# A change to a kernel

A Trainium2 kernel in Tile. Each change is traced through the code before it is run; then its result is given, and at the end why.

## The inputs

From the reference program:

~~~python
D_MODEL = 2048
BATCH = 1
SEQ = 256
DEPTH = 1
HEAD_DIM = 128
N_HEADS_DSA = 8
N_HEADS_MOBA = 8
KV_LATENT = 256
IDX_HEADS = 16
IDX_DIM = 64
DSA_TOPK_MAX = 256
MOBA_BLOCK = 256
MOBA_TOPK_MAX = 3
N_MEM = 256
N_HEADS_MEM = 4
D_FF = -(-8 * D_MODEL // (3 * 256)) * 256
ATTN_Q_BLOCK = 128
MOBA_Q_BLOCK = 64
DSA_WIDTH = N_HEADS_DSA * HEAD_DIM
MOBA_WIDTH = N_HEADS_MOBA * HEAD_DIM
MEM_WIDTH = N_HEADS_MEM * HEAD_DIM
SPLIT_SIZES = (DSA_WIDTH, KV_LATENT, IDX_HEADS * IDX_DIM, IDX_DIM, IDX_HEADS,
               MOBA_WIDTH, MOBA_WIDTH, MOBA_WIDTH, D_MODEL, D_MODEL)
IN_WIDTH = sum(SPLIT_SIZES)
ALPHA = (2.0 * DEPTH) ** 0.25
BETA = (8.0 * DEPTH) ** -0.25
LN_EPS = 1e-5
CHUNK = 64
Q_BLOCK = 128
N_HEADS = 4
BRANCH_W = N_HEADS * HEAD_DIM
N_BRANCH = 3
LEFT_CHUNKS = 8
BAND = (LEFT_CHUNKS + 1) * CHUNK
MAX_REL = 128
N_REL = 2 * MAX_REL + 1
QKVG_COLS = N_BRANCH * 4 * BRANCH_W
IN_COLS = QKVG_COLS + N_HEADS + N_BRANCH * D_MODEL
EPS = 1e-6
NEG = -1e30
def setup_inputs(seed=0):
    out = dict(first_inputs(seed))
    for name, value in second_inputs(seed + 1).items():
        if name != "x":
            out[name + "_2"] = value
    return out
def setup_inputs(seed=0):
    import zlib
    import numpy as np
    out = dict(_drawn_inputs(seed))
    spreads = {}
    factors = {'b_gate': 8.0,
     'kv_norm_g': 8.0,
     'idx_k_norm_g': 8.0,
     'idx_k_norm_b': 8.0,
     'norm_g_2': 7.067,
     'b_f_2': 64.0,
     'b_gate_2': 8.0,
     'qk_norm_g_2': 8.0}
    for name, (base, spread) in spreads.items():
        noise = np.random.default_rng([zlib.crc32(name.encode()), seed]).standard_normal(out[name].shape)
        drawn = base * np.exp(spread * noise) if base else spread * noise
        out[name] = __import__('jax').numpy.asarray(drawn.astype(out[name].dtype))
    for name, factor in factors.items():
        out[name] = (out[name] * factor).astype(out[name].dtype)
    return out
~~~

## The kernel

This version passes the check below. Parts that the changes do not touch are left out, as marked.

~~~python
import numpy as np
from contextlib import ExitStack
import concourse.bass as bass
import concourse.tile as tile
from concourse import mybir
from concourse.masks import make_identity
F32 = mybir.dt.float32
F32R = mybir.dt.float32r
AF = mybir.ActivationFunctionType
OP = mybir.AluOpType
AX = mybir.AxisListType
PSUM = bass.MemoryType.PSUM
S = 256
D = 2048
D_FF = 5632
ALPHA = 2.0 ** 0.25
LN_EPS = 1e-5
EPS = 1e-6
NEG = -1e30
FLOOR = -3.0e38
TAKEN = -3.3e38
SCALE = 128.0 ** -0.5
N_U = 25
N_W = 6
N_R = 6
TAIL = 8
HEAD = 8
V_CUT = 2
PLAN = (0, 3, 1, 4, 2, 5, 6, 7)
FAST = (0, 1, 2)
FFN_GROUPS = ((0, 3), (3, 6), (6, 9), (9, 11))
C_QD, C_KV, C_QI, C_KI, C_WI, C_QM, C_KM, C_VM, C_GA, C_GB = (
    0, 1024, 1280, 2304, 2368, 2384, 3408, 4432, 5456, 7504)
def build(ctx, tc, nc, a):
    def pool(name, bufs, space=None):
        return ctx.enter_context(tc.tile_pool(name=name, bufs=bufs, **({"space": space} if space else {})))
    const = pool("const", 1)
    units = pool("units", N_U)
    raws = pool("raws", N_R)
    his = pool("his", N_W)
    los = pool("los", N_W)
    tmps = pool("tmps", 6)
    bbs = pool("bbs", 3)
    smalls = pool("smalls", 24)
    stat = pool("stat", 4)
    hi1s = pool("hi1s", 2)
    lo1s = pool("lo1s", 2)
    ps_g = pool("ps_g", 4, PSUM)
    ps_m = pool("ps_m", 4, PSUM)
    def unit(shape, dtype=F32, name="u"):
        return units.tile(shape, dtype, name=name, tag="u")
    def tmp(shape, name="tmp"):
        return tmps.tile(shape, F32, name=name, tag="tmp")
    def small(shape, name="sm"):
        return smalls.tile(shape, F32, name=name, tag="sm")
    def tok(tt):
        return slice(tt * 128, (tt + 1) * 128)
    ident = const.tile([128, 128], F32, name="ident")
    make_identity(nc, ident)
    eps5 = const.tile([128, 1], F32, name="eps5")
    nc.vector.memset(eps5, LN_EPS)
    eps6 = const.tile([128, 1], F32, name="eps6")
    nc.vector.memset(eps6, EPS)
    dist1 = const.tile([128, 256], F32, name="dist1")
    nc.gpsimd.iota(dist1, pattern=[[1, 256]], base=-128, channel_multiplier=-1,
                   allow_small_or_imprecise_dtypes=True)
    dist = [dist1[:, 128:], dist1]
    def later(name, fill, strictly=0, tt=1):
        m = const.tile([128, 128 * (tt + 1)], F32, name=name)
        nc.gpsimd.memset(m, 0.0)
        nc.gpsimd.affine_select(out=m, in_=m, compare_op=OP.is_ge, fill=fill, base=128 * tt - strictly,
                                pattern=[[-1, 128 * (tt + 1)]], channel_multiplier=1)
        return m
    c1, s1 = later("causal", NEG), later("strict", NEG, 1)
    causal, strict = [c1[:, 128:], c1], [s1[:, 128:], s1]
    def bcast_load(t, row_ap, n):
        nc.gpsimd.dma_start(t, bass.AP(tensor=row_ap.tensor, offset=row_ap.offset, ap=[[0, 128], [1, n]]))
    def bias_tile(row_ap):
        t = bbs.tile([128, 512], F32, name="bb", tag="bb")
        bcast_load(t, row_ap, 512)
        return t
    def split(src, hi, lo):
        nc.scalar.copy(hi, src)
        nc.vector.tensor_sub(lo, src, hi.bitcast(F32))
    def load_w(chunk_ap, kn, n, pieces=1):
        parts = []
        for k0 in range(0, kn, 2):
            raw = raws.tile([128, 2, n], F32, name="raw", tag="raw")
            for i in range(pieces):
                q = slice(2 * i // pieces, 2 * (i + 1) // pieces)
                nc.sync.dma_start(raw[:, q, :], chunk_ap[:, k0 + q.start:k0 + q.stop, :])
            hi = his.tile([128, 2, n], F32R, name="hi", tag="hi")
            lo = los.tile([128, 2, n], F32R, name="lo", tag="lo")
# ... lines 94 to 98 left out
    def mm3(ps, act, w, tt, first, last):
        ah, al = act
        wh, wl = w
        nc.tensor.matmul(ps, ah[:, tok(tt)], wh, start=first, stop=False)
        nc.tensor.matmul(ps, ah[:, tok(tt)], wl, start=False, stop=False)
        nc.tensor.matmul(ps, al[:, tok(tt)], wh, start=False, stop=last)
    def gemm_panels(panels, n=512, head=0, tail=0):
        items = [(p, k) for p, (_, acts, _) in enumerate(panels) for k in range(len(acts))]
        cut = len(items) - tail
        groups = ([items[:head]] if head else []) + [[i] for i in items[head:cut]] + ([items[cut:]] if tail else [])
        pss, w = {}, {}
        for g in groups:
            for p, k in g:
                if (p, k) not in w:
                    ap = panels[p][0]
                    for i, part in enumerate(load_w(ap[k // 4].rearrange("p (k n) -> p k n", n=n), 4, n)):
                        w[p, k + i] = part
            for tt in range(2):
                for p, k in g:
                    _, acts, evac = panels[p]
                    if tt == 0 and (p, k) == (0, 4):
                        flush()
                    if (p, tt) not in pss:
                        pss[p, tt] = ps_g.tile([128, 512], F32, name="ps_g", tag="ps_g")[:, :n]
                    last = k == len(acts) - 1
                    mm3(pss[p, tt], acts[k], w[p, k], tt, k == 0, last)
                    if tt and k % 2:
                        spare()
                    if last:
                        evac(tt, pss[p, tt])
    def gemm(w_ap, acts, evac, n=512, **kw):
        gemm_panels([(w_ap, acts, evac)], n, **kw)
    def sums_of(pr, q):
        full = tmps.tile([128, 2, 256], F32, name="sfull", tag="tmp")
        nc.vector.tensor_add(full, pr[0][:, 2 * q:2 * q + 2, :].bitcast(F32), pr[1][:, 2 * q:2 * q + 2, :].bitcast(F32))
        z = tmps.tile([128, 4, 128], F32, name="ssum", tag="tmp")
        a11, a21 = full[:, 0, tok(0)], full[:, 0, tok(1)]
        a12, a22 = full[:, 1, tok(0)], full[:, 1, tok(1)]
        nc.vector.tensor_sub(z[:, 0, :], a21, a22)
        nc.vector.tensor_sub(z[:, 1, :], z[:, 0, :], a11)
        nc.vector.tensor_sub(z[:, 2, :], a11, a21)
        nc.vector.tensor_add(z[:, 3, :], a12, z[:, 1, :])
        u = unit([128, 2, 4, 128], F32R, "sums")
        split(z, u[:, 0], u[:, 1])
        return [(u[:, 0, i, :], u[:, 1, i, :]) for i in range(4)]
    idle_q = []
    def spare(n=1):
        while idle_q and n:
            idle_q.pop(0)()
            n -= 1
    later_q = []
    def flush():
        while later_q:
            later_q.pop(0)()
    def sums_later(sums, prs):
        def one(i):
            sums[i] = sums_of(prs[i // 2], i % 2)
        return [lambda i=i: one(i) for i in FAST]
    def mm3s(ps, act, w, first, last):
        (ah, al), (wh, wl) = act, w
        nc.tensor.matmul(ps, ah, wh, start=first, stop=False)
        nc.tensor.matmul(ps, ah, wl, start=False, stop=False)
        nc.tensor.matmul(ps, al, wh, start=False, stop=last)
    def duo(w0, w1, evacs, acts, sums, plan=PLAN, dest=None):
        n = 512
        aps = [w0, w1]
        P = [[ps_g.tile([128, n], F32, name="ps_g", tag="ps_g") for _ in range(2)] for _ in range(2)]
# ... lines 166 to 170 left out
        N = {}
        def at(i, k, tt):
            h, l = acts[2 * i + k]
            return h[:, tok(tt)], l[:, tok(tt)]
        def block(p, i, k):
            j = 2 * i + k
            return aps[p][j // 4].rearrange("p (k n) -> p k n", n=n)[:, j % 4, :]
        def into(tt, p, act, w):
            used[tt][p] += 1
            mm3s(P[tt][p], act, w, used[tt][p] == 1, used[tt][p] == total[tt][p])
        def raw_tile():
            return raws.tile([128, 2, n], F32, name="raw", tag="raw")
        def two(src):
            h = his.tile([128, 2, n], F32R, name="hi", tag="hi")
            l = los.tile([128, 2, n], F32R, name="lo", tag="lo")
            split(src, h, l)
            return (h[:, 0, :], l[:, 0, :]), (h[:, 1, :], l[:, 1, :])
        def seven(i):
# ... lines 189 to 198 left out
            h = hi1s.tile([128, n], F32R, name="hi1", tag="hi1")
            l = lo1s.tile([128, n], F32R, name="lo1", tag="lo1")
# ... lines 201 to 203 left out
            if not N:
                for m in ("1", "5", "7", "6"):
                    N[m] = ps_m.tile([128, n], F32, name="ps_m", tag="ps_m")
# ... lines 207 to 229 left out
        def combine():
            e = dest or [unit([128, 2, n], F32, "add") for _ in range(2)]
            for tt in range(2):
                for p in range(2):
                    add[tt, p] = e[p][:, tt, :]
            nc.scalar.copy(add[0, 0], N["1"])
            nc.vector.tensor_add(add[1, 0], add[0, 0], N["6"])
            nc.vector.tensor_sub(add[0, 1], N["5"], add[1, 0])
            nc.vector.tensor_add(add[1, 0], add[1, 0], N["7"])
            nc.vector.tensor_sub(add[1, 1], N["5"], add[1, 0])
        def finish(tt, p):
            if add:
                nc.vector.tensor_add(add[tt, p], add[tt, p], P[tt][p])
                evacs[p](tt, add[tt, p])
            else:
                evacs[p](tt, P[tt][p])
        rest, flushed = list(plan), False
        while rest:
            i = rest.pop(0)
            if i in sums:
                seven(i)
                if i == fast[-1]:
                    combine()
                    flush()
                    flushed = True
            elif len(rest) <= 1:
                eight([i] + rest)
                rest = []
            else:
                eight([i])
                if not fast and not flushed:
                    flush()
                    flushed = True
        return
    def acts_of(pairs):
        return [(h[:, i, :], l[:, i, :]) for h, l in pairs for i in range(4)]
    def pair(name):
        return (unit([128, 4, 256], F32R, name + "h"), unit([128, 4, 256], F32R, name + "l"))
    def transpose4(src):
        pt = ps_m.tile([128, 4, 128], F32, name="ps_t", tag="ps_m")
        for i in range(4):
            nc.tensor.transpose(pt[:, i, :], src[:, i * 128:(i + 1) * 128], ident)
        return pt
    def to_pair(src, pr, tt):
        pt = transpose4(src)
        split(pt, pr[0][:, :, tok(tt)], pr[1][:, :, tok(tt)])
    def to_unit(src, u, tt):
        nc.scalar.copy(u[:, :, tok(tt)], transpose4(src))
    def load_T(ap4, c, name, pieces=1, after=None, queue=None):
        u = unit([128, 4, 256], F32, name + "raw")
        src = ap4[c].rearrange("p (k t) -> p k t", t=256)
        pr = pair(name)
        for i in range(pieces):
            q = slice(4 * i // pieces, 4 * (i + 1) // pieces)
            (queue or nc.sync).dma_start(u[:, q, :], src[:, q, :])
            n = max(pieces, 2) // pieces
            for h in range(n):
# ... lines 287 to 291 left out
    def rsqrt(out, var, eps):
        nc.scalar.activation(out, var, AF.Sqrt, bias=eps)
        nc.vector.reciprocal(out, out)
    def scores(q, k, tt, w):
        ps = ps_m.tile([128, 2, 256], F32, name="ps_a", tag="ps_m")
        for i in range(2):
            nc.tensor.matmul(ps[:, i, :w], q[i][:, tok(tt)], k[i][:, :w], start=True, stop=True)
        return ps
    def normalise(p, rs):
        r = small([128, 2], "rinv")
        nc.vector.reciprocal(r, rs)
        for i in range(2):
            nc.vector.tensor_scalar(p[:, i, :], p[:, i, :], r[:, i:i + 1], None, op0=OP.mult)
    def softmax(sb, w):
        nm = small([128, 2], "nmax")
        nc.vector.tensor_reduce(nm, sb[:, :, :w], AX.X, OP.max, negate=True)
        rs = small([128, 2], "rsum")
        for i in range(2):
            nc.scalar.activation(sb[:, i, :w], sb[:, i, :w], AF.Exp, bias=nm[:, i:i + 1],
                                 accum_out=rs[:, i:i + 1])
        normalise(sb[:, :, :w], rs)
    def weigh(ps, v, causal_keys=True):
        o = ps_m.tile([128, 2, 256], F32, name="ps_a", tag="ps_m")
        for i in range(2):
            pt = ps_m.tile([128, 4, 128], F32, name="ps_t", tag="ps_m")
# ... lines 317 to 319 left out
            if causal_keys:
                nc.tensor.transpose(pt[:, 2, :], ps[1][:, i, 128:256], ident)
            else:
                nb = 4
                nc.tensor.transpose(pt[:, 2, :], ps[0][:, i, 128:256], ident)
                nc.tensor.transpose(pt[:, 3, :], ps[1][:, i, 128:256], ident)
            pT = tmp([128, 4, 128], "pT")
            nc.scalar.copy(pT[:, :nb, :], pt[:, :nb, :])
            nc.tensor.matmul(o[:, i, :], v(i, 0), pT[:, 0:2, :], start=True, stop=False)
            nc.tensor.matmul(o[:, i, 256 - 128 * (nb - 2):], v(i, 1), pT[:, 2:nb, :], start=False, stop=True)
        return o
    def stream_parts(src, name, panels, first=False, queue=None):
        pss, loaded = {}, {}
        def load(c0, c1):
            for c in range(c0, c1):
                if c not in loaded:
                    loaded[c] = load_T(src, c, name, queue=queue)
        def part(c0, c1):
            for c in range(c0, c1):
                w0 = {}
                def first_w(i):
                    if i % 2 == 0:
                        ap = panels[0][0][c].rearrange("p (k n) -> p k n", n=512)
                        w0[i // 2] = load_w(ap[:, i:i + 2, :], 2, 512, 2)
                lead = first and c == 0
                if lead:
                    loaded[c] = load_T(src, c, name, 4, first_w)
                load(c, c + 1)
                acts = acts_of([loaded[c]])
                if c == 1:
                    flush()
                for p, (w_ap, evac) in enumerate(panels):
                    if c == 0:
                        pss[p] = [ps_g.tile([128, 512], F32, name="ps_g", tag="ps_g") for _ in range(2)]
                    if lead and p == 0:
                        w = w0[0] + w0[1]
                    else:
                        w = load_w(w_ap[c].rearrange("p (k n) -> p k n", n=512), 4, 512)
                    for i in range(4):
                        for tt in range(2):
                            mm3(pss[p][tt], acts[i], w[i], tt, c == 0 and i == 0, c == 3 and i == 3)
                    if c == 3:
                        for tt in range(2):
                            evac(tt, pss[p][tt])
            return [loaded[c] for c in range(c0, c1)]
        part.load = load
        return part
    def stream(src, name, panels, first=False):
        return stream_parts(src, name, panels, first)(0, 4)
    def warm(func, after):
        nc.scalar.activation(small([128, 1], "warm"), after, func, bias=eps5, scale=0.0)
    def into_T(u, sc=None):
        def ev(tt, ps):
            t = tmp([128, 512])
            scaled_copy(t, ps, sc, tt)
            to_unit(t, u, tt)
        return ev
    def scaled_copy(out, ps, sc, tt):
        if sc is None:
            nc.scalar.copy(out, ps)
        else:
            nc.scalar.activation(out, ps, AF.Identity, scale=sc[tt])
    qidxT = [unit([128, 4, 256], F32, "qidxT") for _ in range(2)]
    xT = stream(a["xT"], "xT", [(a["w_qi"][j], into_T(qidxT[j])) for j in range(2)], first=True)
    xA = acts_of(xT)
    norms = unit([128, 384], F32, "norms")
    kvg, kig, kib = norms[:, 0:256], norms[:, 256:320], norms[:, 320:384]
    bcast_load(kvg, a["kv_norm_g"], 256)
    bcast_load(kig, a["idx_k_norm_g"], 64)
    bcast_load(kib, a["idx_k_norm_b"], 64)
    cT = unit([128, 4, 256], F32R, "cT")
    cTh, cTl = cT[:, 0:2, :], cT[:, 2:4, :]
    kidxT = const.tile([128, 256], F32, name="kidxT")
    wsc = [const.tile([128, 16], F32, name=f"wsc{tt}") for tt in range(2)]
    def ev_misc(tt, ps):
        t = tmp([128, 336])
        nc.scalar.copy(t, ps)
        sq = tmp([128, 256], "sq")
        ss = small([128, 1], "ss")
        nc.scalar.activation(sq, t[:, 0:256], AF.Square, accum_out=ss)
        st = small([128, 6], "st6")
        nc.vector.bn_stats(st, t[:, 256:320])
        mv = small([128, 2], "mv")
        nc.vector.bn_aggr(mv, st)
        rs = small([128, 2], "rs2")
        nc.vector.tensor_scalar(rs[:, 0:1], ss, 1.0 / 256, None, op0=OP.mult)
        nc.vector.tensor_copy(rs[:, 1:2], mv[:, 1:2])
        rsqrt(rs, rs, eps5)
        nc.vector.tensor_scalar(wsc[tt], t[:, 320:336], 0.25, None, op0=OP.mult)
        cn = tmp([128, 512], "cn")
        nc.vector.scalar_tensor_tensor(cn[:, 0:256], t[:, 0:256], rs[:, 0:1], kvg, op0=OP.mult, op1=OP.mult)
        kc = tmp([128, 64], "kc")
        nc.vector.scalar_tensor_tensor(kc, t[:, 256:320], mv[:, 0:1], kig, op0=OP.subtract, op1=OP.mult)
        for i in range(2):
            nc.vector.scalar_tensor_tensor(cn[:, 256 + 64 * i:320 + 64 * i], kc, rs[:, 1:2], kib,
                                           op0=OP.mult, op1=OP.add)
        def transposed():
            pt = ps_m.tile([128, 4, 128], F32, name="ps_t", tag="ps_m")
            for i in range(3):
                nc.tensor.transpose(pt[:, i, :], cn[:, i * 128:(i + 1) * 128], ident)
            split(pt[:, 0:2, :], cTh[:, :, tok(tt)], cTl[:, :, tok(tt)])
            nc.scalar.copy(kidxT[:, tok(tt)], pt[:, 2, :])
        later_q.append(transposed)
    gemm(a["w_misc"], xA, ev_misc, n=336)
    def proj_T(w_ap, acts, sc=None, **kw):
        u = unit([128, 4, 256], F32, "projT")
        gemm(w_ap, acts, into_T(u, sc), **kw)
        return u
    def proj_tok(w_ap, acts, sc=None):
        u = unit([128, 2, 512], F32, "projV")
        gemm(w_ap, acts, lambda tt, ps: scaled_copy(u[:, tt, :], ps, sc, tt))
        return u
    kmemT = unit([128, 4, 256], F32, "kmemT")
    stream(a["memT"], "memT", [(a["w_kvm"][0], into_T(kmemT))])
    mdsa = []
    for tt in range(2):
        w = 128 * (tt + 1)
        acc = later(f"score{tt}", FLOOR, tt=tt)
        for bp in range(4):
            for half in range(2):
                pr = slice(64 * half, 64 * half + 64)
                ps = ps_m.tile([128, 2, 256], F32, name="ps_a", tag="ps_m")
                for i in range(2):
                    u = qidxT[bp // 2][pr, (2 * bp + i) % 4, tok(tt)]
                    nc.tensor.matmul(ps[:, i, :w], u, kidxT[pr, :w], start=True, stop=True)
                r = tmp([128, 2, 256], "relu")
                nc.scalar.activation(r[:, :, :w], ps[:, :, :w], AF.Relu, scale=0.125)
                for i in range(2):
                    h = 2 * (2 * bp + i) + half
                    nc.vector.scalar_tensor_tensor(acc, r[:, i, :w], wsc[tt][:, h:h + 1], acc,
                                                   op0=OP.mult, op1=OP.add)
        m8 = small([128, 8], "m8")
        for _ in range(8):
            nc.vector.max(m8, acc)
            nc.vector.match_replace(acc, m8, acc, TAKEN)
        nc.vector.tensor_scalar(acc, acc, -3.2e38, NEG, op0=OP.is_gt, op1=OP.mult)
        nc.vector.tensor_add(acc, acc, causal[tt])
        mdsa.append(acc)
    qdT = [proj_T(a["w_qd"][j], xA) for j in range(2)]
    def load_pairs(ap):
        out = []
        for c in range(2):
            raw = raws.tile([128, 1024], F32, name="raw", tag="raw")
            nc.sync.dma_start(raw, ap[:, c, :])
            hi = his.tile([128, 1024], F32R, name="hi", tag="hi")
            lo = los.tile([128, 1024], F32R, name="lo", tag="lo")
            split(raw, hi, lo)
            out.append((hi, lo))
        return out
    wuk = load_pairs(a["w_ukT"])
    khT = [unit([128, 4, 256], F32, "khT") for _ in range(2)]
    for hp in range(4):
        ps = ps_g.tile([128, 2, 256], F32, name="ps_g", tag="ps_g")
        for i in range(2):
            cols = slice((2 * hp + i) * 128, (2 * hp + i + 1) * 128)
            for c in range(2):
                wh, wl = wuk[c][0][:, cols], wuk[c][1][:, cols]
                nc.tensor.matmul(ps[:, i, :], wh, cTh[:, c, :], start=(c == 0), stop=False)
                nc.tensor.matmul(ps[:, i, :], wh, cTl[:, c, :], start=False, stop=False)
                nc.tensor.matmul(ps[:, i, :], wl, cTh[:, c, :], start=False, stop=(c == 1))
        nc.scalar.copy(khT[hp // 2][:, 2 * (hp % 2):2 * (hp % 2) + 2, :], ps)
    wuv = load_pairs(a["w_uv"])
    vh = [unit([128, 2, 512], F32, "vh") for _ in range(2)]
    for j in range(2):
        for tt in range(2):
            ps = ps_g.tile([128, 512], F32, name="ps_g", tag="ps_g")
            for c in range(2):
                cols = slice(j * 512, (j + 1) * 512)
                mm3(ps, (cTh[:, c, :], cTl[:, c, :]), (wuv[c][0][:, cols], wuv[c][1][:, cols]),
                    tt, c == 0, c == 1)
            nc.scalar.copy(vh[j][:, tt, :], ps)
    def alibi_attention(qT, kT, v, masks):
        out = [pair("o") for _ in range(2)]
        for hp in range(4):
# ... lines 494 to 496 left out
            for tt in range(2):
# ... lines 498 to 506 left out
                softmax(sb, w)
                probs.append(sb)
            def vf(i, sc, hp=hp):
                c = (2 * (hp % 2) + i) * 128
                return v[hp // 2][:, sc, c:c + 128]
            o = weigh(probs, vf)
            pr = out[hp // 2]
            s = slice(2 * (hp % 2), 2 * (hp % 2) + 2)
            split(o, pr[0][:, s, :], pr[1][:, s, :])
        return out
    oa = alibi_attention(qdT, khT, vh, mdsa)
    qmT = [proj_T(a["w_qm"][j], xA) for j in range(2)]
    kmT = [proj_T(a["w_km"][j], xA) for j in range(2)]
    vm = [proj_tok(a["w_vm"][j], xA) for j in range(2)]
    ob = alibi_attention(qmT, kmT, vm, causal)
    def gate_panel(w_ap, acts, row, name, sc=None):
        u = unit([128, 2, 512], F32, name)
        bt = bias_tile(row)
        def ev(tt, ps):
            if sc is None:
                nc.vector.tensor_add(u[:, tt, :], ps, bt)
            else:
                nc.vector.scalar_tensor_tensor(u[:, tt, :], ps, sc[tt], bt, op0=OP.mult, op1=OP.add)
        gemm(w_ap, acts, ev)
        return u
    def gate_pair(w0, w1, acts, sums, rows, sc=None, plan=PLAN):
        us = [unit([128, 2, 512], F32, "gp") for _ in range(2)]
        bts = [bias_tile(r) for r in rows]
        def ev(p):
            def evac(tt, ps):
                if sc is None:
                    nc.vector.tensor_add(us[p][:, tt, :], ps, bts[p])
                else:
                    nc.vector.scalar_tensor_tensor(us[p][:, tt, :], ps, sc[tt], bts[p], op0=OP.mult, op1=OP.add)
            return evac
        duo(w0, w1, (ev(0), ev(1)), acts, sums, plan, us)
        return us
    def cols(row, j):
        return a["b_gate"][0, row, j * 512:(j + 1) * 512]
    ga, xS = {}, {}
    ga[0] = gate_panel(a["w_ga"][0], xA, cols(0, 0), "ga")
    idle_q += sums_later(xS, xT)
    ga[1] = gate_panel(a["w_ga"][1], xA, cols(0, 1), "ga")
    spare(-1)
    gb = {}
    oaA, obA = acts_of(oa), acts_of(ob)
    x = [[unit([128, 1024], F32, "x") for _ in range(2)] for _ in range(2)]
    def xs(tt, j):
        return x[tt][j // 2][:, (j % 2) * 512:(j % 2 + 1) * 512]
    mT = []
    for j in range(4):
        if j == 0:
            gb[0], gb[1] = gate_pair(a["w_gb"][0], a["w_gb"][1], xA, xS, [cols(1, 0), cols(1, 1)])
        if j >= 2:
            ga[j], gb[j] = gate_pair(a["w_ga"][j], a["w_gb"][j], xA, xS, [cols(0, j), cols(1, j)])
        nc.scalar.activation(ga[j], ga[j], AF.Sigmoid)
        nc.scalar.activation(gb[j], gb[j], AF.Sigmoid)
        if j == 3:
            warm(AF.Sqrt, gb[j][:, 1, 511:512])
        gemm(a["w_oa"][j], oaA, lambda tt, ps: nc.vector.tensor_mul(ga[j][:, tt, :], ga[j][:, tt, :], ps))
        pr = pair("mT")
        def ev(tt, ps, j=j, pr=pr):
            nc.vector.tensor_mul(gb[j][:, tt, :], gb[j][:, tt, :], ps)
            nc.vector.tensor_add(gb[j][:, tt, :], gb[j][:, tt, :], ga[j][:, tt, :])
            later_q.append(lambda: to_pair(gb[j][:, tt, :], pr, tt))
        gemm(a["w_ob"][j], obA, ev)
        mT.append(pr)
    for tt in range(2):
        for i in range(2):
            nc.gpsimd.dma_start(x[tt][i], a["x"][0, tok(tt), i * 1024:(i + 1) * 1024])
    stats = {}
    def residual(j, first, last, then=None):
        def ev(tt, ps):
            if first:
                nc.vector.scalar_tensor_tensor(xs(tt, j), xs(tt, j), ALPHA, ps, op0=OP.mult, op1=OP.add)
            else:
                nc.vector.tensor_add(xs(tt, j), xs(tt, j), ps)
            if last:
                if j == 0:
                    stats[tt] = stat.tile([128, 4, 6], F32, name="stats")
                nc.vector.bn_stats(stats[tt][:, j, :], xs(tt, j))
                if j == 3:
                    then(tt)
        return ev
    def columns(name):
        t = const.tile([128, 3, 16], F32, name=name)
        nc.gpsimd.dma_start(t, a[name])
        return t
    lngT, lnbT = columns("lngT"), columns("lnbT")
    def layer_norm_T(g, b, prs, warm_up):
        def ln(tt):
            mv = small([128, 2], "mv")
            nc.vector.bn_aggr(mv, stats[tt])
            rs = small([128, 1], "rs1")
            nc.scalar.activation(rs, mv[:, 1:2], AF.Sqrt, bias=eps5)
            nc.vector.reciprocal(rs, rs)
            if tt and warm_up is not None:
                warm(warm_up, rs)
            for j in range(4):
                nc.vector.tensor_scalar(xs(tt, j), xs(tt, j), mv[:, 0:1], rs, op0=OP.subtract, op1=OP.mult)
                pt = transpose4(xs(tt, j))
                y = tmp([128, 4, 128], "lnT")
                for i in range(4):
                    k = 4 * j + i
                    nc.scalar.activation(y[:, i, :], pt[:, i, :], AF.Identity, scale=g[:, k:k + 1], bias=b[:, k:k + 1])
                hi, lo = [p[:, :, tok(tt)] for p in prs[j]]
                nc.vector.tensor_copy(hi, y)
                nc.vector.tensor_sub(lo, y, hi.bitcast(F32))
        return ln
    def ln_affine(i, then=None):
        b = {}
        def piece(j, tt):
            if tt == 0:
                b[j] = [bias_tile(a[nm][0, i, j * 512:(j + 1) * 512]) for nm in ("ln_g", "ln_b")]
            nc.vector.tensor_mul(xs(tt, j), xs(tt, j), b[j][0])
            nc.vector.tensor_add(xs(tt, j), xs(tt, j), b[j][1])
            if then:
                then(tt, j)
        return [lambda j=j, tt=tt: piece(j, tt) for j in range(4) for tt in range(2)]
    mA = acts_of(mT)
    vmem = unit([128, 2, 512], F32, "vmem")
    v_part = stream_parts(a["memT"], "memT", [(a["w_kvm"][1], lambda tt, ps: nc.scalar.copy(vmem[:, tt, :], ps))],
                          queue=nc.gpsimd)
    v_part.load(0, V_CUT)
    x1T = [pair("x1T") for _ in range(4)]
    ln = layer_norm_T(lngT[:, 0, :], lnbT[:, 0, :], x1T, AF.Exp)
    gemm_panels([(a["w_out"][j], mA, residual(j, True, True, ln)) for j in range(4)], tail=TAIL)
    v_part.load(V_CUT, 4)
    v_part(0, V_CUT)
    qmemT = proj_T(a["w_qmem"][0], acts_of(x1T), head=HEAD)
    probs = {}
    for hp in range(2):
        for tt in range(2):
            ps = scores([qmemT[:, 2 * hp + i, :] for i in range(2)],
                        [kmemT[:, 2 * hp + i, :] for i in range(2)], tt, 256)
            nm = small([128, 2], "nmax")
            nc.vector.tensor_reduce(nm, ps, AX.X, OP.max, negate=True)
            nc.vector.tensor_scalar(nm, nm, SCALE, None, op0=OP.mult)
            rs = small([128, 2], "rsum")
            sb = tmp([128, 2, 256], "prob")
            for i in range(2):
                nc.scalar.activation(sb[:, i, :], ps[:, i, :], AF.Exp, bias=nm[:, i:i + 1], scale=SCALE,
                                     accum_out=rs[:, i:i + 1])
            normalise(sb, rs)
            probs[hp, tt] = sb
    warm(AF.Sqrt, rs[:, 1:2])
    v_part(V_CUT, 4)
    idle_q += ln_affine(0)
    spare(-1)
    omem = pair("omem")
    for hp in range(2):
        o = weigh([probs[hp, tt] for tt in range(2)],
                  lambda i, sc: vmem[:, sc, (2 * hp + i) * 128:(2 * hp + i + 1) * 128], causal_keys=False)
        s = slice(2 * hp, 2 * hp + 2)
        split(o, omem[0][:, s, :], omem[1][:, s, :])
    oA = acts_of([omem])
    x2T = [pair("x2T") for _ in range(4)]
    ln = layer_norm_T(lngT[:, 1, :], lnbT[:, 1, :], x2T, AF.Silu)
    gemm_panels([(a["w_omem"][j], oA, residual(j, True, True, ln)) for j in range(4)], tail=TAIL)
    x2A = acts_of(x2T)
    hT = {}
    x2S = {}
    def ffn_in(j):
        sg = {}
        def ev_g(tt, ps):
            sg[tt] = tmp([128, 512], "sg")
            nc.scalar.activation(sg[tt], ps, AF.Silu)
            if j == 10 and tt:
                warm(AF.Sqrt, sg[tt][:, 511:512])
        hT[j] = pair("hT")
        def ev_u(tt, ps):
            nc.vector.tensor_mul(sg[tt], sg[tt], ps)
            later_q.append(lambda: to_pair(sg[tt], hT[j], tt))
        if j == 0:
            idle_q.extend(sums_later(x2S, x2T) + ln_affine(1))
            gemm(a["w_fi"][0], x2A, ev_g, head=HEAD)
            gemm(a["w_fi"][1], x2A, ev_u)
            spare(-1)
        else:
            duo(a["w_fi"][2 * j], a["w_fi"][2 * j + 1], (ev_g, ev_u), x2A, x2S, PLAN)
    g3 = const.tile([128, 2, 16], F32, name="g3")
    ngT = const.tile([128, 16], F32, name="ngT")
    nc.gpsimd.dma_start(ngT, a["ngT"])
    nc.vector.tensor_mul(g3[:, 0, :], lngT[:, 2, :], ngT)
    nc.vector.tensor_mul(g3[:, 1, :], lnbT[:, 2, :], ngT)
    groups = [range(j0, j1) for j0, j1 in FFN_GROUPS]
    for gi, g in enumerate(groups):
# ... lines 694 to 699 left out
        flush()
        acts = acts_of([hT[q] for q in g])
        if last:
            hnT = [pair("hnT") for _ in range(4)]
            ln = layer_norm_T(g3[:, 0, :], g3[:, 1, :], hnT, None)
        gemm_panels([(a[f"w_fo{gi}"][j], acts, residual(j, gi == 0, last, ln)) for j in range(4)], tail=TAIL if last else 0)
    hA = acts_of(hnT)
    qkg = const.tile([128, 4], F32, name="qkg")
    nc.gpsimd.dma_start(qkg, a["qkgT"])
    bf = const.tile([4, 1], F32, name="bf")
    nc.gpsimd.dma_start(bf, a["b_f_2"].rearrange("o h -> h o"))
    first = []
    ss3 = [small([128, 4], "ss4") for _ in range(2)]
    def sum_squares(tt, j):
        t = tmp([128, 512], "sq")
        nc.scalar.activation(t, xs(tt, j), AF.Square, accum_out=ss3[tt][:, j:j + 1])
    idle_q += ln_affine(2, sum_squares)
    gemm(a["w_qkvg"][0, 3], hA, lambda tt, ps: first.append(ps), head=HEAD)
    spare(-1)
    x_kept = nc.dram_tensor("x_kept", (2, 2, 128, 1024), F32, kind="Internal").ap()
    for tt in range(2):
        for i in range(2):
            nc.gpsimd.dma_start(x_kept[tt, i], x[tt][i])
    r3 = []
    for tt in range(2):
        r = const.tile([128, 1], F32, name=f"r3{tt}")
        nc.vector.tensor_reduce(r, ss3[tt], AX.X, OP.add)
        nc.vector.tensor_scalar(r, r, 1.0 / D, None, op0=OP.mult)
        rsqrt(r, r, eps6)
        r3.append(r)
    sgT = []
    for n in range(3):
        u = unit([128, 4, 256], F32, "sgT")
        def ev(tt, ps, u=u):
            t = tmp([128, 512])
            scaled_copy(t, ps, r3, tt)
            later_q.append(lambda: nc.scalar.activation(u[:, :, tok(tt)], transpose4(t), AF.Silu))
        if n == 0:
            for tt in range(2):
                ev(tt, first[tt])
        else:
            gemm(a["w_qkvg"][n, 3], hA, ev)
        sgT.append(u)
    fraw = const.tile([128, 16, 4], F32, name="fraw")
    nc.sync.dma_start(fraw, a["w_f"].rearrange("p (k n) -> p k n", n=4))
    fh = const.tile([128, 16, 4], F32R, name="fh")
    fl = const.tile([128, 16, 4], F32R, name="fl")
    split(fraw, fh, fl)
    fa, fb = unit([4, 4, 256], F32, "fa"), unit([4, 4, 256], F32, "fb")
    fz, fe, fu, fl1 = [fa[:, i, :] for i in range(4)]
    fm, r3row = fb[:, 0, :], fb[:, 1, :]
    pick = fb[:, 2:4, :].rearrange("p a (b c) -> p (a b) c", c=128)
    ps = ps_m.tile([4, 256], F32, name="ps_a", tag="ps_m")
    for tt in range(2):
        nc.tensor.matmul(ps[:, tok(tt)], r3[tt].to_broadcast([128, 4]), ident, start=True, stop=True)
    nc.vector.tensor_copy(r3row, ps)
    ps = ps_m.tile([4, 256], F32, name="ps_a", tag="ps_m")
    for k in range(16):
        nc.tensor.matmul(ps, fh[:, k, :], hA[k][0], start=(k == 0), stop=False)
        nc.tensor.matmul(ps, fh[:, k, :], hA[k][1], start=False, stop=False)
        nc.tensor.matmul(ps, fl[:, k, :], hA[k][0], start=False, stop=(k == 15))
    nc.vector.tensor_mul(fz, r3row, ps)
    nc.vector.tensor_scalar(fz, fz, bf, None, op0=OP.add)
    nc.vector.scalar_tensor_tensor(fe, fz, -1.0, fz, op0=OP.mult, op1=OP.min)
    nc.scalar.activation(fe, fe, AF.Exp)
    nc.vector.tensor_scalar(fu, fe, 1.0, None, op0=OP.add)
    nc.scalar.activation(fl1, fu, AF.Ln)
    nc.vector.tensor_scalar(fu, fu, -1.0, None, op0=OP.add)
    nc.vector.tensor_scalar(fm, fu, 0.0, None, op0=OP.is_equal)
    nc.vector.tensor_add(fl1, fl1, fm)
    nc.vector.tensor_add(fu, fu, fm)
# ... lines 771 to 776 left out
    for tt in range(2):
        ps = ps_m.tile([128, 4], F32, name="ps_a", tag="ps_m")
        nc.tensor.transpose(ps, fz[:, tok(tt)], ident[0:4, 0:4])
        c = const.tile([128, 4], F32, name=f"ccol{tt}")
        nc.vector.tensor_copy(c, ps)
        ccol.append(c)
    nc.gpsimd.memset(pick, 1.0)
    nc.gpsimd.affine_select(out=pick, in_=pick, compare_op=OP.is_equal, fill=0.0, base=0,
                            pattern=[[1, 4], [0, 128]], channel_multiplier=-1)
    crow = unit([128, 4, 256], F32, "crow")
    for hp in range(2):
        ps = ps_m.tile([128, 2, 256], F32, name="ps_a", tag="ps_m")
        for i in range(2):
            nc.tensor.matmul(ps[:, i, :], pick[:, 2 * hp + i, :], fz, start=True, stop=True)
        nc.scalar.copy(crow[:, 2 * hp:2 * hp + 2, :], ps)
    def proj_norm_T(w_ap, g):
        u = unit([128, 4, 256], F32, "projN")
        def ev(tt, ps):
            t = tmp([128, 4, 128])
            scaled_copy(t, ps.rearrange("p (h d) -> p h d", d=128), r3, tt)
            sq = tmp([128, 4, 128], "sq")
            nc.scalar.activation(sq, t, AF.Square)
            ss = small([128, 4], "ss4")
            nc.vector.tensor_reduce(ss, sq, AX.X, OP.add)
            nc.vector.tensor_scalar(ss, ss, 1.0 / 128, None, op0=OP.mult)
            rsqrt(ss, ss, eps6)
            nc.vector.tensor_mul(t, t, ss[:, :, None].to_broadcast([128, 4, 128]))
            nc.scalar.activation(u[:, :, tok(tt)], transpose4(t.rearrange("p h d -> p (h d)")),
                                 AF.Identity, scale=qkg[:, g:g + 1])
        gemm(w_ap, hA, ev)
        return u
    ysT = []
    def branch_out(n, hp, o, pr):
        s = slice(2 * hp, 2 * hp + 2)
        t = tmp([128, 2, 256], "ys")
        nc.vector.tensor_mul(t, sgT[n][:, s, :], o)
        split(t, pr[0][:, s, :], pr[1][:, s, :])
    def heads(qT, kT, hp):
        return [qT[:, 2 * hp + i, :] for i in range(2)], [kT[:, 2 * hp + i, :] for i in range(2)]
    qT = proj_norm_T(a["w_qkvg"][0, 0], 0)
    kT = proj_norm_T(a["w_qkvg"][0, 1], 1)
    v = proj_tok(a["w_qkvg"][0, 2], hA, r3)
    ysT.append(pair("ysa"))
    for hp in range(2):
        q, k = heads(qT, kT, hp)
        probs = []
        for tt in range(2):
# ... lines 824 to 832 left out
            softmax(sb, w)
            probs.append(sb)
        o = weigh(probs, lambda i, sc: v[:, sc, (2 * hp + i) * 128:(2 * hp + i + 1) * 128])
        branch_out(0, hp, o, ysT[0])
    rb = [unit([128, 4, 128 * (tt + 1)], F32, f"rb{tt}") for tt in range(2)]
    nc.gpsimd.dma_start(rb[0], a["rel0"])
    nc.gpsimd.dma_start(rb[1], a["rel1"])
    nc.vector.memset(rb[0][0:64, :, 64:128], NEG)
    nc.vector.memset(rb[1][0:64, :, 192:256], NEG)
    qT = proj_norm_T(a["w_qkvg"][1, 0], 2)
    kT = proj_norm_T(a["w_qkvg"][1, 1], 3)
    v1 = proj_tok(a["w_qkvg"][1, 2], hA, r3)
    ysT.append(pair("ysb"))
    for hp in range(2):
        q, k = heads(qT, kT, hp)
        probs = []
        for tt in range(2):
# ... lines 850 to 854 left out
            softmax(sb, w)
            probs.append(sb)
        o = weigh(probs, lambda i, sc: v1[:, sc, (2 * hp + i) * 128:(2 * hp + i + 1) * 128])
        branch_out(1, hp, o, ysT[1])
# ... lines 859 to 864 left out
    for tt in range(2):
# ... lines 866 to 875 left out
    for tt in range(2):
# ... lines 877 to 885 left out
    def gate2(n, j):
        return gate_panel(a["w_g2"][n, j], hA, a["b_gate_2"][0, n * D + j * 512:n * D + (j + 1) * 512], "g2", r3)
    def gate2_pair(n0, j0, n1, j1):
        return gate_pair(a["w_g2"][n0, j0], a["w_g2"][n1, j1], hA, hS,
                         [a["b_gate_2"][0, n * D + j * 512:n * D + (j + 1) * 512] for n, j in ((n0, j0), (n1, j1))],
                         r3)
    hS = {}
    early = {0: gate2(0, 0)}
    for tt in range(2):
# ... lines 895 to 900 left out
    def stick_out():
        for hp in range(2):
            o = weigh([zt[tt][:, 2 * hp:2 * hp + 2, :] for tt in range(2)],
                      lambda i, sc: v2[:, sc, (2 * hp + i) * 128:(2 * hp + i + 1) * 128])
            branch_out(2, hp, o, ysT[2])
    later_q.append(stick_out)
    mT2 = []
    for j in range(4):
        pr = pair("mT2")
        acc = None
# ... lines 911 to 916 left out
        for n in range(3):
            if n not in g:
                g[n] = gate2(n, j)
            nc.scalar.activation(g[n], g[n], AF.Sigmoid)
            def ev(tt, ps, g=g[n], n=n, prev=acc, pr=pr):
                nc.vector.tensor_mul(g[:, tt, :], g[:, tt, :], ps)
                if prev is not None:
                    nc.vector.tensor_add(g[:, tt, :], g[:, tt, :], prev[:, tt, :])
                if n == 2:
                    later_q.append(lambda: to_pair(g[:, tt, :], pr, tt))
# ... lines 927 to 930 left out
    for tt in range(2):
        for i in range(2):
            nc.gpsimd.dma_start(x[tt][i], x_kept[tt, i])
    def ev_out(j):
        def ev(tt, ps):
            nc.vector.tensor_add(xs(tt, j), xs(tt, j), ps)
            nc.sync.dma_start(a["out"][0, tok(tt), j * 512:(j + 1) * 512], xs(tt, j))
        return ev
    gemm_panels([(a["w_out2"][j], acts_of(mT2), ev_out(j)) for j in range(4)], tail=TAIL)
def _panels(w, n=512, kc=4):
    k, m = w.shape
    t = w.reshape(k // (128 * kc), kc, 128, m // n, n)
    return np.ascontiguousarray(t.transpose(3, 0, 2, 1, 4)).reshape(m // n, k // (128 * kc), 128, kc * n)
# ... lines 944 to 948 left out
    for nm, t in (("xT", f["x"]), ("memT", f["mem"])):
# ... lines 950 to 972 left out
    for nm in ("kv_norm_g", "idx_k_norm_g", "idx_k_norm_b", "b_gate", "ln_g", "ln_b", "norm_g_2", "b_f_2", "b_gate_2"):
# ... lines 974 to 989 left out
def kernel(**inputs):
    import concourse.bacc as _bacc
    from concourse.bass_utils import run_bass_kernel_spmd
    arrays = _lay_out(inputs)
    nc = _bacc.Bacc("TRN2", target_bir_lowering=False, num_devices=1)
    a = {k: nc.dram_tensor(k, v.shape, mybir.dt.from_np(v.dtype), kind="ExternalInput").ap()
         for k, v in arrays.items()}
    a["out"] = nc.dram_tensor("out", (1, S, D), F32, kind="ExternalOutput").ap()
    with tile.TileContext(nc) as tc, ExitStack() as ctx:
        build(ctx, tc, nc, a)
    r = run_bass_kernel_spmd(nc, [arrays], core_ids=[0])
    return r.results[0]["out"]
~~~

## The check

Each version is built for the chip and then run in the instruction-level simulator with its race detector on. The run must end, and the outputs must be finite and agree with the reference within bounds. A version can fail by a data race, a semaphore race, a deadlock, NaN or inf, wrong values, a read of memory that it has not written, or a refusal by the build. The simulator fills memory that was never written with NaN and refuses most reads of bytes that still belong to an earlier tile. Tile gives a tile its slot at its first write; tiles of one tag take their slots in the order in which the code first writes them, while other ready work may be reordered; a deadlock over slots is found when the kernel is built.

## Change 1, to the kernel above

~~~diff
--- before.py
+++ after.py
@@ -25,7 +25,7 @@
 N_R = 6
 TAIL = 8
 HEAD = 8
-V_CUT = 2
+M_CUT = 2
 PLAN = (0, 3, 1, 4, 2, 5, 6, 7)
 FAST = (0, 1, 2)
 FFN_GROUPS = ((0, 3), (3, 6), (6, 9), (9, 11))
@@ -40,7 +40,7 @@
     his = pool("his", N_W)
     los = pool("los", N_W)
     tmps = pool("tmps", 6)
-    bbs = pool("bbs", 3)
+    bbs = pool("bbs", 4)
     smalls = pool("smalls", 24)
     stat = pool("stat", 4)
     hi1s = pool("hi1s", 2)
@@ -65,8 +65,9 @@
     nc.gpsimd.iota(dist1, pattern=[[1, 256]], base=-128, channel_multiplier=-1,
                    allow_small_or_imprecise_dtypes=True)
     dist = [dist1[:, 128:], dist1]
-    def later(name, fill, strictly=0, tt=1):
-        m = const.tile([128, 128 * (tt + 1)], F32, name=name)
+    def later(name, fill, strictly=0, tt=1, m=None):
+        if m is None:
+            m = const.tile([128, 128 * (tt + 1)], F32, name=name)
         nc.gpsimd.memset(m, 0.0)
         nc.gpsimd.affine_select(out=m, in_=m, compare_op=OP.is_ge, fill=fill, base=128 * tt - strictly,
                                 pattern=[[-1, 128 * (tt + 1)]], channel_multiplier=1)
@@ -122,7 +123,7 @@
                         pss[p, tt] = ps_g.tile([128, 512], F32, name="ps_g", tag="ps_g")[:, :n]
                     last = k == len(acts) - 1
                     mm3(pss[p, tt], acts[k], w[p, k], tt, k == 0, last)
-                    if tt and k % 2:
+                    if tt and k % 2 and k >= head:
                         spare()
                     if last:
                         evac(tt, pss[p, tt])
@@ -368,11 +369,14 @@
         return stream_parts(src, name, panels, first)(0, 4)
     def warm(func, after):
         nc.scalar.activation(small([128, 1], "warm"), after, func, bias=eps5, scale=0.0)
-    def into_T(u, sc=None):
+    def into_T(u, sc=None, defer=False):
         def ev(tt, ps):
             t = tmp([128, 512])
             scaled_copy(t, ps, sc, tt)
-            to_unit(t, u, tt)
+            if defer:
+                later_q.append(lambda: to_unit(t, u, tt))
+            else:
+                to_unit(t, u, tt)
         return ev
     def scaled_copy(out, ps, sc, tt):
         if sc is None:
@@ -389,7 +393,8 @@
     bcast_load(kib, a["idx_k_norm_b"], 64)
     cT = unit([128, 4, 256], F32R, "cT")
     cTh, cTl = cT[:, 0:2, :], cT[:, 2:4, :]
-    kidxT = const.tile([128, 256], F32, name="kidxT")
+    index = unit([128, 640], F32, "index")
+    kidxT = index[:, 0:256]
     wsc = [const.tile([128, 16], F32, name=f"wsc{tt}") for tt in range(2)]
     def ev_misc(tt, ps):
         t = tmp([128, 336])
@@ -429,12 +434,10 @@
         u = unit([128, 2, 512], F32, "projV")
         gemm(w_ap, acts, lambda tt, ps: scaled_copy(u[:, tt, :], ps, sc, tt))
         return u
-    kmemT = unit([128, 4, 256], F32, "kmemT")
-    stream(a["memT"], "memT", [(a["w_kvm"][0], into_T(kmemT))])
     mdsa = []
     for tt in range(2):
         w = 128 * (tt + 1)
-        acc = later(f"score{tt}", FLOOR, tt=tt)
+        acc = later(f"score{tt}", FLOOR, tt=tt, m=index[:, 256 + 128 * tt:256 + 128 * tt + w])
         for bp in range(4):
             for half in range(2):
                 pr = slice(64 * half, 64 * half + 64)
@@ -615,24 +618,26 @@
         return ln
     def ln_affine(i, then=None):
         b = {}
+        def ask(j):
+            b[j] = [bias_tile(a[nm][0, i, j * 512:(j + 1) * 512]) for nm in ("ln_g", "ln_b")]
         def piece(j, tt):
-            if tt == 0:
-                b[j] = [bias_tile(a[nm][0, i, j * 512:(j + 1) * 512]) for nm in ("ln_g", "ln_b")]
+            if tt == 0 and j + 1 < 4:
+                ask(j + 1)
             nc.vector.tensor_mul(xs(tt, j), xs(tt, j), b[j][0])
             nc.vector.tensor_add(xs(tt, j), xs(tt, j), b[j][1])
             if then:
                 then(tt, j)
+        ask(0)
         return [lambda j=j, tt=tt: piece(j, tt) for j in range(4) for tt in range(2)]
     mA = acts_of(mT)
+    kmemT = unit([128, 4, 256], F32, "kmemT")
     vmem = unit([128, 2, 512], F32, "vmem")
-    v_part = stream_parts(a["memT"], "memT", [(a["w_kvm"][1], lambda tt, ps: nc.scalar.copy(vmem[:, tt, :], ps))],
-                          queue=nc.gpsimd)
-    v_part.load(0, V_CUT)
+    k_part = stream_parts(a["memT"], "memT", [(a["w_kvm"][0], into_T(kmemT, defer=True))], queue=nc.gpsimd)
+    k_part.load(0, M_CUT)
     x1T = [pair("x1T") for _ in range(4)]
     ln = layer_norm_T(lngT[:, 0, :], lnbT[:, 0, :], x1T, AF.Exp)
     gemm_panels([(a["w_out"][j], mA, residual(j, True, True, ln)) for j in range(4)], tail=TAIL)
-    v_part.load(V_CUT, 4)
-    v_part(0, V_CUT)
+    memA = acts_of(k_part(0, 4))
     qmemT = proj_T(a["w_qmem"][0], acts_of(x1T), head=HEAD)
     probs = {}
     for hp in range(2):
@@ -650,7 +655,7 @@
             normalise(sb, rs)
             probs[hp, tt] = sb
     warm(AF.Sqrt, rs[:, 1:2])
-    v_part(V_CUT, 4)
+    gemm(a["w_kvm"][1], memA, lambda tt, ps: nc.scalar.copy(vmem[:, tt, :], ps))
     idle_q += ln_affine(0)
     spare(-1)
     omem = pair("omem")
~~~

### Trace

1. The hunks, in order.
 - `V_CUT` becomes `M_CUT = 2`.
 - `bbs` goes from 3 to 4 slots of 2048 bytes.
 - `later` takes an optional target `m`.
 - `gemm_panels` calls `spare()` only for `k >= head`.
 - `into_T` gains `defer`, which queues `to_unit` on `later_q`.
 - `kidxT` leaves `const` and becomes `index[:, 0:256]`, a view of a `units` tile [128, 640] F32.
 - The early `kmemT` tile and its `stream(a["memT"], ...)` are removed.
 - `acc` becomes a view of `index` at column 256 + 128·tt, width w.
 - `ln_affine` asks for bias tiles one column panel ahead.
 - `v_part` is replaced by `k_part`, which fills `kmemT` on the gpsimd queue. `memA` is kept for a later `gemm` that fills `vmem`.

2. Names. `V_CUT` was used in `v_part.load(0, V_CUT)`, `v_part.load(V_CUT, 4)`, `v_part(0, V_CUT)` and `v_part(V_CUT, 4)`. All four are rewritten, and `M_CUT` is read once. `v_part` has no remaining use in the printed lines. Nothing dangles there.

3. Space. `bbs` adds 2048 bytes per partition. `const` loses `kidxT` (1024), `score0` (512) and `score1` (1024), which is 2560. The `units` slot stays at 4096 bytes, since 640·4 = 2560 is below that. The total falls by 512 bytes.

4. Views of `index`. tt=0 takes columns 256:384, tt=1 takes 384:640, and `kidxT` takes 0:256. They are disjoint and end exactly at 640. `memset` and `affine_select` on gpsimd write SBUF, which is legal for that engine.

5. Who writes `kidxT`, and when? The only writer is `nc.scalar.copy(kidxT[:, tok(tt)], pt[:, 2, :])`. It sits inside `transposed()`, and `ev_misc` does not run that function; it does `later_q.append(transposed)`. The write is therefore emitted only when some `flush()` runs after the misc evacuations.

6. The misc gemm by hand. The call is `gemm(a["w_misc"], xA, ev_misc, n=336)`, with 16 items, head 0, tail 0. Its one `flush()` fires at tt=0 with (p, k) = (0, 4), when nothing from misc is queued. `evac` fires at k = 15, for tt=0 and then tt=1. After the gemm `later_q` holds two `transposed` closures that have not run.

7. What drained them before the change? The removed line `stream(a["memT"], "memT", [(a["w_kvm"][0], into_T(kmemT))])` did. Inside `part`, `if c == 1: flush()` ran both closures, so `kidxT[:, 0:256]` and `cT` were written before `mdsa` was built.

8. Is there another flush between the misc gemm and the first read? The lines after the gemm are the definitions of `proj_T` and `proj_tok`, then `mdsa = []`, then the loop over tt. `later(...)` resembles a queue call by name, but it only does a `memset` and an `affine_select`. The score loop uses `nc.tensor.matmul`, `nc.scalar.activation`, `nc.vector.scalar_tensor_tensor`, `max` and `match_replace`, none of which pops `later_q`. The next `flush()` is in `proj_T(a["w_qd"][0], xA)` at (0, 4), after both trips over tt.

9. First trip, tt=0, bp=0, half=0: w = 128, and `acc` is `index[:, 256:384]`. The `memset` in `later` is the first write to the `index` tile, so that is where it gets its slot. The matmul then reads `kidxT[pr, :w]`, which is `index[0:64, 0:128]`. No instruction traced so far has written those columns. A middle trip (tt=0, half=1) reads partitions 64:128 of the same columns. The last one (tt=1) reads `index[64:128, 0:256]`, equally unwritten.

10. Could Tile move the later `scalar.copy` ahead of the matmul? Its dependencies follow the traced order. The matmul read is traced first and the copy afterwards, so the copy is a write after a read and has to wait for the matmul. No schedule puts it in front.

11. What do the bytes hold? The slot is either one of the 25 never used, filled with NaN, or one that an xT raw tile gave up, still holding the earlier tile's data. Either way the read is of bytes this tile has not written. It is met at the operand read, before any NaN could reach an output.

12. The remaining places: `cT`. It is also written in `transposed()`, but its first reader is the `khT` loop, after the `qdT` gemms have flushed. That use is in order.

13. The deferred `kmemT`. `k_part(0, 4)` queues two `to_unit` closures at c = 3, after its own flush at c = 1. `proj_T(a["w_qmem"][0], ..., head=HEAD)` then flushes at (0, 4), in the first group at tt=0. The first read of `kmemT` is in `scores`, after that. The two `tmp` tiles wait with no other `tmp` allocation between, against 6 slots. The same pattern that fails in step 8 is covered here.

14. Unit slots around `memA`. During `qmemT` the live units are `x` 4, `x1T` 8, memT pairs 8, `kmemT` 1, `qmemT` 1, and then `vmem` 1: 23 of 25. During the `w_out` gemm they are mT 8, x 4, memT chunks 0 and 1 taking 4, and x1T 8: 24. Both fit.

15. `ln_affine`. `ask(0)` takes 2 bias tiles and piece (0, 0) asks for 2 more, filling all 4. Piece (1, 0) asks for j=2 after piece (0, 1) has used panel 0. The slots turn over. For `ln_affine(2)`, with `head=8`, `spare()` runs at k = 9, 11, 13 and 15, and `spare(-1)` drains the rest.

16. Weighing. The left-out lines (in `load_T`, `load_w`, `weigh` and elsewhere) do not lie between the queued write and the early read. One fault stands, and it is certain on every schedule: with the memT stream gone, its flush is gone too, and the indexer score matmuls read `kidxT` before anything writes it. The forecast is a read of unwritten memory at the first score matmul. NaN in the scores is the less likely way for it to be reported.

Verdict before the run: it reads memory that it has not written, or goes out of bounds (chance of passing: 3 in 100).

### Result

The version read memory that it had not written, or went out of bounds.

~~~text
RuntimeError: Attempt to read data for sbuf tensor index_491 (id: 80) accessed memory that's uninitialized
~~~

## Trying a fix

Step 9 names the read: `index_491` is the `index` tile, whose `kidxT` columns the first score matmul reads while both `transposed` closures still wait in `later_q`. The removed memT stream held their flush, so one `flush()` is needed ahead of the score loop.

~~~diff
--- before.py
+++ after.py
@@ -435,4 +435,5 @@
         gemm(w_ap, acts, lambda tt, ps: scaled_copy(u[:, tt, :], ps, sc, tt))
         return u
+    flush()
     mdsa = []
     for tt in range(2):
~~~

Both closures now run after the misc gemm, so all 256 columns of `kidxT` are written before any score matmul; columns 256:640 are filled by `later`. No tile is added. `cT` and `index` join `qidxT`, the `xT` pairs and `norms`: 13 of 25 unit slots. The two waiting `cn` tiles fit in 6. The deferred `kmemT` and the four bias slots remain the untested parts; their orders recount well, so a hidden second fault is the smaller risk. Chance of passing: 90 in 100.

The patched version passed the check.

The run confirms that the queued writes were the fault, and that the deferred `kmemT` and the four bias slots pass as one version; neither was tested alone, and the patched version was not run on a chip. The patch cures the fault and keeps the whole change. It gives up letting the six transposes wait for a point inside a following gemm. Directly after `gemm(a["w_misc"], xA, ev_misc, n=336)` would serve equally.

## Why change 1 failed

The deciding rule comes from the code: a queued closure emits nothing until `flush()` pops it. Tile orders accesses as traced, so a copy traced after the matmul cannot move ahead of its read. A chip would be harmed too (not run): no index keys are there before the matmul, so the scores would come from leftover bytes.

The trace in hindsight. Steps 5 to 8 decided it and hold, and step 9 found the first read. Step 11 left open whether the bytes would be fresh or an earlier tile's; the message says uninitialized. Recounts agree: 2048 added against 2560 removed in step 3, 24 and 23 units in step 14. No second fault was named, and the patched version's pass bears out steps 12 to 15 as far as the check reaches. Step 16 set aside `load_T`, `load_w` and `weigh` as left out, and the finding does not rest on them.

To carry over. When a change removes or moves a block that drains a queue of deferred closures, list what is queued at that point and check that another flush comes before the first read of each buffer those closures write.
